# A change to a kernel

A Trainium2 kernel in raw Bass. Each change is traced through the code before it is run; then its result is given, and at the end why.

## The inputs

From the reference program:

~~~python
D_MODEL = 2048
BATCH = 1
SEQ = 256
DEPTH = 1
HEAD_DIM = 128
N_MIX_HEADS = D_MODEL // HEAD_DIM
NSA_HEADS = N_MIX_HEADS // 2
NSA_KV_GROUPS = 2
NSA_HPG = NSA_HEADS // NSA_KV_GROUPS
NSA_CMP_STRIDE = 16
NSA_CMP_LEN = 2 * NSA_CMP_STRIDE
NSA_SEL_BLOCK = 64
NSA_TOPN = 16
NSA_WINDOW = 512
NSA_FORCE_BONUS = 1.0e4
MOBA_HEADS = N_MIX_HEADS - NSA_HEADS
MOBA_BLOCK = 256
MOBA_TOPK = 3
Q_BLK = 64
MEM_LEN = 256
XA_HEADS = 4
XA_DIM = 128
PEER_HEADS = 8
PEER_NKEYS = 128
PEER_NEXPERTS = PEER_NKEYS * PEER_NKEYS
PEER_QDIM = 256
PEER_TOPK = 16
PEER_TOK_BLK = 128
DN_ALPHA = (2 * DEPTH) ** 0.25
DN_BETA = (8 * DEPTH) ** -0.25
LN_EPS = 1e-5
NSA_Q_COLS = NSA_HEADS * HEAD_DIM
NSA_KV_COLS = NSA_KV_GROUPS * HEAD_DIM
NSA_GATE_COLS = NSA_HEADS * 3
MOBA_COLS = MOBA_HEADS * HEAD_DIM
IN_SPLITS = [NSA_Q_COLS] + [NSA_KV_COLS] * 6 + [NSA_GATE_COLS] + [MOBA_COLS] * 3
IN_COLS = sum(IN_SPLITS)
kernel_name = 'nsa_moba_peer_deepnorm_hybrid'
def setup_inputs(seed: int = 0) -> dict:
    key = jax.random.key(seed)
    ks = jax.random.split(key, 24)
    nrm = lambda k, shape, s: jax.random.normal(k, shape, jnp.float32) * s
    L = DEPTH
    return {
        'x': nrm(ks[0], (BATCH, SEQ, D_MODEL), 1.0),
        'mem': nrm(ks[1], (BATCH, MEM_LEN, D_MODEL), 1.0),
        'w_in': nrm(ks[2], (L, D_MODEL, IN_COLS), D_MODEL ** -0.5),
        'cmp_pe_k': nrm(ks[3], (L, NSA_CMP_LEN, HEAD_DIM), 0.1),
        'cmp_w1_k': nrm(ks[4], (L, NSA_CMP_LEN, HEAD_DIM, HEAD_DIM), (NSA_CMP_LEN * HEAD_DIM) ** -0.5),
        'cmp_w2_k': nrm(ks[5], (L, HEAD_DIM, HEAD_DIM), HEAD_DIM ** -0.5),
        'cmp_pe_v': nrm(ks[6], (L, NSA_CMP_LEN, HEAD_DIM), 0.1),
        'cmp_w1_v': nrm(ks[7], (L, NSA_CMP_LEN, HEAD_DIM, HEAD_DIM), (NSA_CMP_LEN * HEAD_DIM) ** -0.5),
        'cmp_w2_v': nrm(ks[8], (L, HEAD_DIM, HEAD_DIM), HEAD_DIM ** -0.5),
        'w_out': nrm(ks[9], (L, NSA_Q_COLS + MOBA_COLS, D_MODEL), DN_BETA * (NSA_Q_COLS + MOBA_COLS) ** -0.5),
        'ln1_g': 1.0 + nrm(ks[10], (L, D_MODEL), 0.01),
        'ln1_b': nrm(ks[11], (L, D_MODEL), 0.01),
        'xa_wq': nrm(ks[12], (L, D_MODEL, XA_HEADS * XA_DIM), D_MODEL ** -0.5),
        'xa_wkv': nrm(ks[13], (L, D_MODEL, 2 * XA_HEADS * XA_DIM), D_MODEL ** -0.5),
        'xa_wo': nrm(ks[14], (L, XA_HEADS * XA_DIM, D_MODEL), DN_BETA * (XA_HEADS * XA_DIM) ** -0.5),
        'ln2_g': 1.0 + nrm(ks[15], (L, D_MODEL), 0.01),
        'ln2_b': nrm(ks[16], (L, D_MODEL), 0.01),
        'peer_wq': nrm(ks[17], (L, D_MODEL, PEER_HEADS * PEER_QDIM), D_MODEL ** -0.5),
        'peer_subkeys': nrm(ks[18], (L, PEER_HEADS, 2, PEER_NKEYS, PEER_QDIM // 2), (PEER_QDIM // 2) ** -0.5),
        'peer_u': nrm(ks[19], (L, PEER_NEXPERTS, D_MODEL), D_MODEL ** -0.5),
        'peer_v': nrm(ks[20], (L, PEER_NEXPERTS, D_MODEL), DN_BETA),
        'ln3_g': 1.0 + nrm(ks[21], (L, D_MODEL), 0.01),
        'ln3_b': nrm(ks[22], (L, D_MODEL), 0.01),
    }
def setup_inputs(seed=0):
    import zlib
    import numpy as np
    out = dict(_drawn_inputs(seed))
    spreads = {}
    factors = {'cmp_pe_k': 7.832, 'ln3_g': 5.529, 'ln3_b': 5.651}
    for name, (base, spread) in spreads.items():
        noise = np.random.default_rng([zlib.crc32(name.encode()), seed]).standard_normal(out[name].shape)
        drawn = base * np.exp(spread * noise) if base else spread * noise
        out[name] = __import__('jax').numpy.asarray(drawn.astype(out[name].dtype))
    for name, factor in factors.items():
        out[name] = (out[name] * factor).astype(out[name].dtype)
    return out
~~~

## The kernel

This version passes the check below. Parts that the changes do not touch are left out, as marked.

~~~python
from contextlib import ExitStack
import concourse.bass as bass
from concourse import mybir
F32 = mybir.dt.float32
F32R = mybir.dt.float32r
U32 = mybir.dt.uint32
ALU = mybir.AluOpType
ACT = mybir.ActivationFunctionType
AX_X = mybir.AxisListType.X
P = 128
T = 256
TT = T // P
D = 2048
KO = D // P
NQ = D // 512
HD = 128
NSA_H, MOBA_H, GROUPS = 8, 8, 2
CMP_STRIDE, CMP_LEN = 16, 32
N_CMP = T // CMP_STRIDE - 1
XA_H = 4
PEER_H, NKEYS, TOPK = 8, 128, 16
SCALE = float(HD) ** -0.5
ALPHA = 2.0 ** 0.25
EPS = 1e-5
# ... lines 25 to 38 left out
S_XO = 77
S_PQ = 81
# ... lines 41 to 49 left out
R = 4
AHEAD = R - 1
RP = 8
RV = 4
RH = 3
ND = 192
# ... lines 56 to 59 left out
N_NQ, N_GATE, N_MQK, N_XK, N_XQ, N_PQ, N_U = 8, 16, 17, 33, 37, 41, 57
B_KS, B_KW, B_NQ, B_MQ = 0, 2, 4, 12
# ... lines 62 to 65 left out
A_XO = A_H1 + XA_H
A_H2 = A_XO + 8
UNITS = 24
DEEP = 3
# ... lines 70 to 79 left out
class Steps:
    def __init__(self, eng, sem):
        self.eng, self.sem, self.n = eng, sem, 0
    def done(self, ins):
        ins.then_inc(self.sem, 1)
        self.n += 1
    def settle(self):
        self.eng.wait_ge(self.sem, self.n)
def build(nc, a):
    with ExitStack() as ctx:
        def sb(name, shape, dt=F32, c=ctx):
            return c.enter_context(nc.sbuf_tensor(name, shape, dt))
        def sem(name):
            return ctx.enter_context(nc.semaphore(name))
        bank = [ctx.enter_context(nc.psum_tensor(f"bank{i}", [P, 512], F32)) for i in range(8)]
        with ExitStack() as c0:
# ... lines 96 to 98 left out
            actT_hi = sb("actT_hi", [P, KO, T], F32R, c0)
            actT_lo = sb("actT_lo", [P, KO, T], F32R, c0)
# ... lines 101 to 109 left out
        ident = sb("ident", [P, P])
        stats = sb("stats", [P, TT, NQ, 6])
        mv2 = sb("mv2", [P, TT, 2])
        rstd = sb("rstd", [P, TT])
# ... lines 114 to 125 left out
        hres = sb("hres", [P, TT, D])
# ... lines 127 to 151 left out
        with ExitStack() as c1:
            gb = sb("gb", [P, 2, D], c=c1)
# ... lines 154 to 166 left out
        h2T = sb("h2T", [P, KO, ND])
# ... lines 168 to 218 left out
        landed = [sem(f"landed{r}") for r in range(R)]
        hi_ready = sem("hi_ready")
        lo_ready = sem("lo_ready")
        slots_done = sem("slots_done")
# ... lines 223 to 230 left out
        dve_nb = sem("dve_nb")
# ... lines 232 to 235 left out
        gb_landed = sem("gb_landed")
        subk_landed = sem("subk_landed")
        act_hi = sem("act_hi")
        act_lo = sem("act_lo")
        pool_step = sem("pool_step")
        consts = sem("consts")
        dve_step = sem("dve_step")
# ... lines 243 to 267 left out
        pv_done = sem("pv_done")
        var_ready = sem("var_ready")
        rstd_ready = sem("rstd_ready")
        ln_ready = sem("ln_ready")
        ht_done = sem("ht_done")
        xs_ready = sem("xs_ready")
        xm_ready = sem("xm_ready")
        xe_done = sem("xe_done")
        xp_ready = sem("xp_ready")
# ... lines 277 to 282 stand in the diff
        te_done = sem("te_done")
        pick_ready = sem("pick_ready")
        idx_psum = sem("idx_psum")
        idx_out = sem("idx_out")
        oh1_ready = sem("oh1_ready")
        oh2_ready = sem("oh2_ready")
        g_mm = sem("g_mm")
        g_out = sem("g_out")
        stage_out = [sem(f"stage_out{i}") for i in range(2)]
# ... lines 292 to 304 left out
        h2_ready = sem("h2_ready")
# ... lines 306 to 318 left out
        def _(sp):
# ... lines 320 to 324 left out
            with sp.Fori(0, rounds) as i:
                for r in range(R):
                    sp.wait_ge(lo_ready, i * R + (r + 1))
                    sp.dma_start(ring_raw[:, r, :], a["stream"][i * R + (R + r)]).then_inc(landed[r], 16)
            for s in range(R + rounds * R, S_U0):
                sp.wait_ge(lo_ready, s - R + 1)
                sp.dma_start(ring_raw[:, s % R, :], a["stream"][s]).then_inc(landed[s % R], 16)
            sp.wait_ge(lo_ready, S_U0)
            for x in range(RP):
                if x == R:
                    sp.wait_ge(slots_done, S_U0)
# ... lines 336 to 352 left out
            for j in range(NQ):
                sp.wait_ge(ln_ready, 16 + 2 * (j + 1))
                cols = slice(j * 512, (j + 1) * 512)
                sp.dma_start(a["out"].rearrange("(t p) d -> p t d", p=P)[:, :, cols], hres[:, :, cols]).then_inc(stored, 16)
            sp.wait_ge(stored, 16 * NQ)
        @block.gpsimd
        def _(pool):
# ... lines 360 to 377 left out
            for h in range(NSA_H):
                pool.tensor_scalar(distc[:, :, h, :], distc[:, :, h, :], SLOPES[2 * h], None, ALU.mult).then_inc(consts, 1)
            pool.wait_ge(act_lo, A_X)
            pool.dma_start(pe_raw[:], a["peT"]).then_inc(const_landed, 16)
            pool.dma_start(w2[:], a["w2"]).then_inc(const_landed, 16)
            for u in range(UNITS):
                pool.wait_ge(r_ready, u + 1)
                for t, (c0, c1) in enumerate(((0, P), (P, 384))):
                    pool.tensor_scalar(z[:, u % DEEP, c0:c1], z[:, u % DEEP, c0:c1], rr[:, u % DEEP, t:t + 1], None,
                                       ALU.mult).then_inc(p_ready, 1)
            pool.wait_ge(act_lo, A_MIX)
            pool.dma_start(hres[:], a["x"]).then_inc(res_landed, 16)
            pool.dma_start(mem_raw[:], a["memT"]).then_inc(mem_landed, 16)
            for k in range(2):
                if k:
                    pool.wait_ge(ln_ready, 8)
                for j, name in enumerate((f"ln{k + 1}_g", f"ln{k + 1}_b")):
                    pool.dma_start(gb[:, j, :], a[name].partition_broadcast(P)).then_inc(gb_landed, 16)
            pool.wait_ge(ln_ready, 16)
            pool.dma_start(subk[:], a["subkT"]).then_inc(subk_landed, 16)
            pool.iota(iota_row[:], [[1, P]], base=0, channel_multiplier=0, allow_small_or_imprecise_dtypes=True).then_inc(consts, 1)
            pool.wait_ge(slots_done, S_U0)
            for half in range(2):
                pool.dma_start(hrow[half * NS:(half + 1) * NS, :], hres[NS:P, 1, :]).then_inc(hrow_landed, 16)
# ... lines 402 to 419 left out
            for j, name in enumerate(("ln3_g", "ln3_b")):
                pool.dma_start(gb3[:, j, :], a[name].partition_broadcast(P)).then_inc(gb_landed, 16)
        @block.tensor
        def _(pe):
            PASSES = ((0, 0), (0, 1), (1, 0))
            ring = (ring_hi, ring_lo)
            act = (actT_hi, actT_lo)
            def block_slot(s, n, lap=None, fresh=None, tiles=(0, KO)):
                if tiles[0] == 0:
                    pe.wait_ge(lo_ready, s + 1 if lap is None else lap + (s + 1))
                for k in range(*tiles):
                    if fresh and k % 4 == 0:
                        pe.wait_ge(act_lo, fresh[k // 4])
                    for i, (w, x) in enumerate(PASSES):
                        last = pe.matmul(bank[n % 2][:, 0:T], ring[w][:, s % R, k * P:(k + 1) * P], act[x][:, k, :],
                                         start=(k == 0 and i == 0), stop=(k == KO - 1 and i == 2))
                if tiles[1] == KO:
                    last.then_inc(slots_done, 1)
            def row_slot(s, q, nq, outs, fresh=None):
                r = s % R
                pe.wait_ge(lo_ready, s + 1)
                if fresh:
                    pe.wait_ge(act_lo, fresh)
                for t in range(TT):
                    for j in range(4):
                        k = 4 * q + j
                        for n, (x, w) in enumerate(PASSES):
                            last = pe.matmul(outs[t][:, :], act[x][:, k, t * P:(t + 1) * P],
                                             ring[w][:, r, j * 512:(j + 1) * 512],
                                             start=(q == 0 and j == 0 and n == 0),
                                             stop=(q == nq - 1 and j == 3 and n == 2))
                last.then_inc(slots_done, 1)
            def pair(m):
                return bank[2 + 2 * (m % 2)], bank[3 + 2 * (m % 2)]
# ... lines 454 to 457 left out
            def compress(kv):
                out = bank[6 + kv]
                pe.wait_ge(blocks_lo, kv + 1)
                for half in range(2):
                    s = (S_W1K, S_W1V)[kv] + half
                    pe.wait_ge(lo_ready, s + 1)
                    for j in range(16):
# ... lines 465 to 468 left out
                        last = pe.matmul(out[:, 0:32], w[1], blocks_hl[:, l, 0, :], start=False, stop=(l == CMP_LEN - 1),
                                         skip_group_check=True)
                    last.then_inc(slots_done, 1)
# ... lines 472 to 485 left out
            for t in range(TT):
                last = pe.transpose(bank[7][:, t * P:(t + 1) * P], gateT[:, t * P:(t + 1) * P], ident[:])
            last.then_inc(gate_psum, 1)
            pe.wait_ge(kc_ready, 1)
            for t in range(TT):
                for h in range(NSA_H):
                    g = h // (NSA_H // GROUPS)
                    c = (t * NSA_H + h) * 16
                    last = pe.matmul(bank[6][:, c:c + 16], qkT[:, B_NQ + h, t * P:(t + 1) * P], kcT[:, 16 * g:16 * g + 16],
                                     start=True, stop=True)
            last.then_inc(sc_psum, 1)
# ... lines 497 to 503 left out
            for h in range(NSA_H):
                last = pe.matmul(bank[4 + h // 4][:, (h % 4) * P:(h % 4 + 1) * P], hid_m[:, h, :], w2[:, 1, :],
                                 start=True, stop=True)
                if h % 4 == 3:
                    last.then_inc(vc_psum, 1)
            pe.wait_ge(pc_ready, 1)
            for t in range(TT):
                last = pe.transpose(bank[7][:, t * P:(t + 1) * P], pc[:, t].rearrange("p h n -> p (h n)"), ident[:])
            last.then_inc(pct_psum, 1)
# ... lines 513 to 518 left out
            def turn(u):
# ... lines 520 to 522 left out
                for i in range(3):
                    last = pe.transpose(bank[6 + u % 2][:, i * P:(i + 1) * P], z[:, u % DEEP, i * P:(i + 1) * P], ident[:])
                last.then_inc(pt_done, 1)
# ... lines 526 to 567 left out
            for j in range(NQ):
                if j >= 2:
                    pe.wait_ge(dve_nb, 2 * (j - 1))
# ... lines 571 to 575 left out
            pe.wait_ge(dve_nb, 6)
            def turn_residual(kq, banks, ready):
                pe.wait_ge(ln_ready, ready)
                for t in range(TT):
                    for i in range(4):
                        k = 4 * kq + i
                        last = pe.transpose(bank[banks[t]][:, i * P:(i + 1) * P], hres[:, t, k * P:(k + 1) * P], ident[:])
                    last.then_inc(ht_done, 1)
            for q in range(4):
                row_slot(S_XV + q, q, 4, pair(7))
                if q == 0:
                    pe.wait_ge(dve_nb, 8)
                if q >= 2:
                    pe.wait_ge(act_lo, A_MEM + 2 * (q - 1))
                turn_residual(q, HT_BANKS[q % 2], 2 * (q + 1))
            for b in range(XA_H):
                pe.wait_ge(tb_out, N_XQ + b - 1)
                block_slot(S_XQ + b, N_XQ + b, fresh=[A_MEM + 2 * (q + 1) for q in range(4)] if b == 0 else None)
            pe.wait_ge(tb_out, N_PQ)
            pe.wait_ge(act_nb, 8)
            for h in range(XA_H):
                for t in range(TT):
                    last = pe.matmul(bank[2 + h][:, t * T:(t + 1) * T], xq[:, h, t * P:(t + 1) * P], xk[:, h, :],
                                     start=True, stop=True)
                last.then_inc(xs_ready, 1)
            for h in range(XA_H):
# ... lines 602 to 604 left out
                for kb in range(2):
                    for t in range(TT):
                        c = kb * T + t * P
                        last = pe.transpose(bank[6 + h % 2][:, c:c + P], xp[:, h, t * T + kb * P:t * T + kb * P + P], ident[:])
                last.then_inc(xt_done, 1)
                pe.wait_ge(xt_out, h + 1)
                if h >= 2:
                    pe.wait_ge(act_lo, A_H1 + h - 1)
                for kb in range(2):
                    last = pe.matmul(bank[h % 2][:, 0:T], xv[:, kb, h * HD:(h + 1) * HD], xpT[:, h % 2, kb * T:(kb + 1) * T],
# ... lines 615 to 632 stand in the diff
            for t in range(TT):
                for b in range(16):
                    last = pe.matmul(bank[4 * t + b // 4][:, (b % 4) * P:(b % 4 + 1) * P], pq[:, b, t * P:(t + 1) * P],
                                     subk[:, b, :], start=True, stop=True)
                last.then_inc(key_psum, 1)
            pe.wait_ge(key_out, 4)
            pe.wait_ge(h2_ready, 8)
            def early_slot(k, tiles=(0, KO)):
                if tiles[0] == 0:
                    pe.wait_ge(tb_out, N_U + k - 1)
                    pe.wait_ge(x_part[k % RP], 16 * (k // RP + 1))
                for ko in range(*tiles):
                    last = pe.matmul(bank[(N_U + k) % 2][:, 0:ND], experts[:, k % RP, ko * P:(ko + 1) * P], h2T[:, ko, :],
                                     start=(ko == 0), stop=(ko == KO - 1))
                if tiles[1] == KO:
                    last.then_inc(u_done, 1)
            for k in range(CHOICE_S - 1):
                early_slot(k)
            for t in range(TT):
                pe.wait_ge(pick_ready, t + 1)
                for c in range(3):
                    last = pe.transpose(bank[2 + t][:, c * P:(c + 1) * P], pick[:, t, c].rearrange("p h k -> p (h k)"), ident[:])
                last.then_inc(idx_psum, 1)
            early_slot(CHOICE_S - 1)
            for n in range(QUADS):
# ... lines 658 to 661 left out
                for j in range(QUAD):
                    last = pe.matmul(bank[4 + n % 4][:, j * P:(j + 1) * P], oh2[:, n % 2, j, :], oh1[:, n % 2, j, :],
                                     start=True, stop=True)
                last.then_inc(g_mm, 1)
# ... lines 666 to 676 left out
            for c in range(N_EARLY):
# ... lines 678 to 681 left out
                for j in V0_LAST if final else V0_FIRST:
# ... lines 683 to 687 left out
                    last = split_products(c % 8, hi[:, cols], lo[:, cols], [bank[b] for b in V0_BANKS[j]], c == 0, final)
                    if final and j != V0_LAST[-1]:
                        last.then_inc(v_bank, 1)
                last.then_inc(v_used, 1)
            def folded(j):
                pe.wait_ge(v_out, 4 + 2 * (NQ * (LATE_G - 1) + j + 1))
                if j >= 2:
                    pe.wait_ge(dve_nb, 16 + j - 1)
# ... lines 696 to 698 left out
            for g in range(LATE_G):
                for i in range(8):
# ... lines 701 to 708 left out
                    for ko in range(KO):
                        last = pe.matmul(bank[(N_U + c) % 2][:, 0:ND], tile[:, ko * P:(ko + 1) * P], h2T[:, ko, :],
                                         start=(ko == 0), stop=(ko == KO - 1))
                    last.then_inc(u_done, 1)
                if g == 0:
                    pe.wait_ge(c_out, NQ)
                for j in range(NQ):
                    pe.wait_ge(v_out, 4 + max(0, 2 * (NQ * g + j - 1)))
                    for half in range(2):
# ... lines 718 to 720 left out
                        for c4 in range(4):
# ... lines 722 to 724 left out
                            cols = slice(c4 * 512, (c4 + 1) * 512)
                            last = split_products(c, hi[:, cols], lo[:, cols], pair(j), c == 0, c == 7)
                        last.then_inc(v_used, 1)
# ... lines 728 to 731 left out
            folded(NQ - 1)
        @block.scalar
        def _(act):
            st = Steps(act, act_step)
            def high(s, lap=None):
                r, laps = s % R, 16 * (s // R + 1)
                act.wait_ge(landed[r], laps if lap is None else lap * (16 // R) + laps)
                if lap is not None:
                    act.wait_ge(slots_done, lap + (s - AHEAD))
# ... lines 741 to 749 stand in the diff
                    act.copy(dst(t), bank[2 + 2 * (m % 2) + t][:, :]).then_inc(act_nb, 1)
            def block_out(s, n, dst, scale=None, lap=None):
                act.wait_ge(slots_done, s + 1 if lap is None else lap + (s + 1))
                if scale is None:
                    ins = act.copy(dst, bank[n % 2][:, 0:T])
                else:
                    ins = act.mul(dst, bank[n % 2][:, 0:T], scale)
                ins.then_inc(tb_out, 1)
            for k in range(4):
                q = slice(4 * k, 4 * k + 4)
                act.wait_ge(x_landed[k], 16)
                act.copy(actT_hi[:, q, :], act_raw[:, q, :]).then_inc(act_hi, 1)
                if k < AHEAD:
                    high(k)
            for n in range(8):
                high(n + AHEAD)
                if n == 0:
                    act.wait_ge(act_lo, A_X)
                block_out(n, n, cmpT[:, n, 0:T] if n < 4 else qkT[:, n - 4, :])
            def blocks_high(kv):
                act.wait_ge(blocks_ready, kv + 1)
                act.copy(blocks_hl[:, :, 0, :], blocks[:]).then_inc(blocks_hi, 1)
            def hidden(kv):
                act.wait_ge(slots_done, (S_W1K, S_W1V)[kv] + 2)
                act.copy(hpart[:, kv, :], bank[6 + kv][:, 32:64]).then_inc(hid_part, 1)
# ... lines 775 to 777 left out
            for s in range(S_W1K, S_NQ):
                high(s + AHEAD)
            hidden(0)
            blocks_high(1)
            for b in range(NSA_H):
                high(S_NQ + b + AHEAD)
                block_out(S_NQ + b, N_NQ + b, qkT[:, B_NQ + b, :], SCALE)
            act.wait_ge(kc_psum, 1)
            act.copy(kcT[:], bank[6][:, 128:160]).then_inc(kc_ready, 1)
# ... lines 787 to 804 left out
            for b in range(2):
                act.wait_ge(vc_psum, b + 1)
                act.copy(vcm[:, 4 * b:4 * b + 4, :].rearrange("p h d -> p (h d)"), bank[4 + b][:, :]).then_inc(vc_ready, 1)
            act.wait_ge(pct_psum, 1)
            act.copy(pcT[:], bank[7][:, 0:T]).then_inc(pct_ready, 1)
# ... lines 810 to 815 left out
            def turned_out(u):
# ... lines 817 to 819 left out
                act.copy(pT[:, u % 2, :], bank[6 + u % 2][:, 0:384]).then_inc(pt_out, 1)
            def out_of_bank(u):
                h, i, kind = units[u][2], u // 3, u % 3
                if kind:
                    act.wait_ge(pv_done, u + 1)
                    act.copy(heads[:, h, :], bank[3 if kind == 2 else 2][:, 0:T]).then_inc(head_out, 1)
# ... lines 826 to 843 left out
            act.wait_ge(slots_done, S_WOUT)
            for k in range(4):
                q = slice(4 * k, 4 * k + 4)
                act.wait_ge(head_out, 16)
                act.copy(actT_hi[:, q, :], heads[:, q, :]).then_inc(act_hi, 1)
            for s in range(S_WOUT, S_XK):
                high(s + AHEAD)
                if s >= S_XK - 4:
                    k = s - (S_XK - 4)
                    q = slice(4 * k, 4 * k + 4)
                    act.wait_ge(mem_landed, 16)
                    act.wait_ge(slots_done, s + 1)
                    act.copy(actT_hi[:, q, :], mem_raw[:, q, :]).then_inc(act_hi, 1)
            high(S_XK + AHEAD)
            deviation(1)
            for b in range(XA_H):
                if b:
                    high(S_XK + b + AHEAD)
                block_out(S_XK + b, N_XK + b, xk[:, b, :])
            def residual_high(kq, first):
                for t in range(TT):
                    act.wait_ge(ht_done, first + 2 * kq + t + 1)
                    act.copy(actT_hi[:, 4 * kq:4 * kq + 4, t * P:(t + 1) * P],
                             bank[HT_BANKS[kq % 2][t]][:].rearrange("p (k t) -> p k t", k=4)).then_inc(act_hi, 1)
            for q in range(4):
                high(S_XV + q + AHEAD)
                act.wait_ge(slots_done, S_XV + q + 1)
                residual_high(q, 0)
            rows_out(S_XV + 3, 7, lambda t: xv[:, t, :])
            for b in range(XA_H):
                high(S_XQ + b + AHEAD)
                block_out(S_XQ + b, N_XQ + b, xq[:, b, :])
            for h in range(XA_H):
                act.wait_ge(xm_ready, h + 1)
                for t in range(TT):
                    act.activation(xp[:, h, t * T:(t + 1) * T], bank[2 + h][:, t * T:(t + 1) * T], ACT.Exp,
                                   bias=xm[:, h, t:t + 1], scale=SCALE, accum_out=xr[:, h, t:t + 1]).then_inc(xe_done, 1)
            for h in range(XA_H):
                act.wait_ge(xt_done, h + 1)
                if h >= 2:
                    act.wait_ge(xo_done, h - 1)
# ... lines 885 to 900 stand in the diff
                block_out(S_PQ + b, N_PQ + b, pq[:, b, :])
            act.wait_ge(key_psum, 1)
            for i in range(4):
                act.copy(sc[:, 4 * i:4 * i + 4, :].rearrange("p b k -> p (b k)"), bank[i][:, :]).then_inc(key_out, 1)
            def early_activation(k):
                act.wait_ge(u_done, k + 1)
                act.activation(early_chunk(k), bank[(N_U + k) % 2][:, 0:ND], ACT.Gelu_apprx_tanh).then_inc(tb_out, 1)
            for k in range(CHOICE_S):
                early_activation(k)
# ... lines 910 to 913 left out
                if k == CHOICE_S - 2:
                    for t in range(TT):
                        act.wait_ge(idx_psum, t + 1)
                        act.copy(idxT[:, :, t * P:(t + 1) * P],
                                 bank[2 + t][:, 0:384].rearrange("p (c t) -> p c t", c=3)).then_inc(idx_out, 1)
            for n in range(QUADS):
# ... lines 920 to 924 left out
                act.copy(stage[:, b, :, q4 * QUAD:(q4 + 1) * QUAD],
# ... lines 926 to 935 left out
            def v_high(m):
# ... lines 937 to 942 left out
                act.copy(v_split(m)[0], tile).then_inc(v_hi, 1)
            def w_high(c):
# ... lines 945 to 947 left out
                act.copy(w_split[:, c % 8, 0:ND], wt[:, c % 2, :]).then_inc(w_hi, 1)
# ... lines 949 to 967 left out
            for n, j in enumerate(V0_LAST):
                if n < NQ - 1:
# ... lines 970 to 972 left out
                act.copy(accC[:, j * 512:(j + 1) * 512], bank[V0_BANKS[j][1]][:, :]).then_inc(c_out, 1)
            for g in range(EARLY_G, GROUPS_P):
                for i in range(8):
# ... lines 976 to 978 left out
                    act.activation(ga[:, i % 2, :], bank[(N_U + i) % 2][:, 0:ND], ACT.Gelu_apprx_tanh).then_inc(tb_out, 1)
                    if i:
                        w_high(c - 1)
                    if 3 <= i < 3 + RH:
                        v_high(8 * g + i - 3)
                w_high(8 * g + 7)
                for i in range(8):
                    if i + RH < 8:
                        v_high(8 * g + i + RH)
# ... lines 988 to 994 stand in the diff
            def low(s, lap=None):
                r = s % R
                dve.wait_ge(hi_ready, s + 1 if lap is None else lap + (s + 1))
                dve.tensor_tensor(ring_lo[:, r, :], ring_raw[:, r, :], ring_hi[:, r, :].bitcast(F32),
                                  ALU.subtract).then_inc(lo_ready, 1)
            def part(ap, src):
                return dve.tensor_tensor(ap[1], src, ap[0].bitcast(F32), ALU.subtract)
            for k in range(4):
                q = slice(4 * k, 4 * k + 4)
                dve.wait_ge(act_hi, k + 1)
                part((actT_hi[:, q, :], actT_lo[:, q, :]), act_raw[:, q, :]).then_inc(act_lo, 1)
                if k < AHEAD:
                    low(k)
            dve.wait_ge(act_lo, A_X)
            st.done(dve.memset(cmpT[:, :, T:], 0.0))
            for s in range(4):
                low(s + AHEAD)
            def blocks_sum(kv):
                dve.wait_ge(const_landed, 32)
                for g in range(GROUPS):
                    src = cmpT[:, 2 * kv + g, 0:CW]
                    windows = bass.AP(src.tensor, src.offset, [src.ap[0], [1, CMP_LEN], [CMP_STRIDE, 16]])
                    ins = dve.tensor_tensor(blocks[:, :, 16 * g:16 * g + 16], windows,
                                            pe_raw[:, kv, :].unsqueeze(2).broadcast_to([P, CMP_LEN, 16]), ALU.add)
                    st.done(ins)
                st.settle()
                dve.sem_inc(blocks_ready, 1)
            def blocks_low(kv):
                dve.wait_ge(blocks_hi, kv + 1)
                part((blocks_hl[:, :, 0, :], blocks_hl[:, :, 1, :]), blocks[:]).then_inc(blocks_lo, 1)
            def hidden_sum(kv):
                dve.wait_ge(hid_part, kv + 1)
                dve.tensor_tensor(hpart[:, kv, :], hpart[:, kv, :], bank[6 + kv][:, 0:32], ALU.add).then_inc(hid_sum, 1)
# ... lines 1028 to 1067 left out
            dve.tensor_tensor(thn(zc), thn(zc), wide(mc), ALU.subtract).then_inc(zc_ready, 1)
# ... lines 1069 to 1086 left out
            def biased(u):
# ... lines 1088 to 1092 left out
                dve.scalar_tensor_tensor(out=z[:, u % DEEP, :], in0=dist[:], scalar=slope, in1=bank[4 + u % 2][:, 0:384],
                                         op0=ALU.mult, op1=ALU.add).then_inc(z_done, 1)
# ... lines 1095 to 1110 left out
            def moba_blocks(upto):
                nonlocal done
                while done < min(upto, 2 * MOBA_H):
                    low(S_MQK + done + AHEAD)
# ... lines 1115 to 1125 left out
            def add_rows(s, bank0, j, scale, nb, stat):
                for t in range(TT):
                    h = hres[:, t, j * 512:(j + 1) * 512]
                    dve.scalar_tensor_tensor(out=h, in0=h, scalar=scale, in1=bank[bank0 + t][:, :], op0=ALU.mult,
                                             op1=ALU.add).then_inc(dve_nb, 1)
                if stat:
                    dve.wait_ge(dve_nb, nb)
                    for t in range(TT):
                        st.done(dve.bn_stats(stats[:, t, j, :], hres[:, t, j * 512:(j + 1) * 512]))
            def norm(gains, n, meanwhile=()):
                spare = list(meanwhile)
                st.settle()
                for t in range(TT):
                    st.done(dve.bn_aggr(mv2[:, t, :], stats[:, t].rearrange("p j c -> p (j c)")))
                st.settle()
                st.done(dve.tensor_scalar(rstd[:], mv2[:, :, 1], EPS, None, ALU.add))
                st.settle()
                dve.reciprocal(rstd[:], rstd[:]).then_inc(var_ready, 1)
# ... lines 1144 to 1152 stand in the diff
                        for t in range(TT):
                            st.done(dve.scalar_tensor_tensor(out=hres[:, t, c], in0=hres[:, t, c], scalar=mv2[:, t, 0:1],
                                                             in1=gains[:, 0, c], op0=ALU.subtract, op1=ALU.mult))
                    if j:
                        c = slice((j - 1) * 512, j * 512)
                        dve.wait_ge(dve_step, marked)
                        for t in range(TT):
                            dve.scalar_tensor_tensor(out=hres[:, t, c], in0=hres[:, t, c], scalar=rstd[:, t:t + 1],
                                                     in1=gains[:, 1, c], op0=ALU.mult, op1=ALU.add).then_inc(ln_ready, 1)
                    if spare and j == 2:
                        spare.pop(0)()
            def add_folded(j):
                h = hres[:, 1, j * 512:(j + 1) * 512]
                dve.wait_ge(back_ready, j + 1)
                dve.scalar_tensor_tensor(out=h, in0=h, scalar=ALPHA, in1=bank[6 + j % 2][:, :], op0=ALU.mult,
                                         op1=ALU.add).then_inc(dve_nb, 1)
                dve.wait_ge(dve_nb, 16 + j + 1)
                st.done(dve.bn_stats(stats[:, 1, j, :], h))
# ... lines 1171 to 1178 stand in the diff
            for k in range(4):
                q = slice(4 * k, 4 * k + 4)
                dve.wait_ge(act_hi, A_X + k + 1)
                part((actT_hi[:, q, :], actT_lo[:, q, :]), heads[:, q, :]).then_inc(act_lo, 1)
            for j in range(NQ):
                for q in range(4):
                    s = S_WOUT + 4 * j + q
                    low(s + AHEAD)
                    if j == NQ - 1:
                        k = slice(4 * q, 4 * q + 4)
                        dve.wait_ge(act_hi, A_MIX + q + 1)
                        part((actT_hi[:, k, :], actT_lo[:, k, :]), mem_raw[:, k, :]).then_inc(act_lo, 1)
                dve.wait_ge(slots_done, s + 1)
                dve.wait_ge(res_landed, 16)
                add_rows(s, 2 + 2 * ((3 + j) % 2), j, ALPHA, 2 * (j + 1), True)
            norm(gb, 1, [lambda: low(S_XK + AHEAD), lambda: low(S_XK + 1 + AHEAD)])
            for s in range(S_XK + 2, S_XV):
                low(s + AHEAD)
            for q in range(4):
                low(S_XV + q + AHEAD)
                residual_low(q, A_MEM)
            for s in range(S_XQ, S_XO):
                low(s + AHEAD)
            for h in range(XA_H):
                dve.wait_ge(xs_ready, h + 1)
                st.done(dve.tensor_reduce(xm[:, h, :], bank[2 + h][:].rearrange("p (t k) -> p t k", t=TT), AX_X, ALU.max))
                st.settle()
                dve.tensor_scalar(xm[:, h, :], xm[:, h, :], -SCALE, None, ALU.mult).then_inc(xm_ready, 1)
            for h in range(XA_H):
                dve.wait_ge(xe_done, 2 * (h + 1))
                st.done(dve.reciprocal(xr[:, h, :], xr[:, h, :]))
                st.settle()
                for t in range(TT):
                    dve.tensor_scalar(xp[:, h, t * T:(t + 1) * T], xp[:, h, t * T:(t + 1) * T], xr[:, h, t:t + 1], None,
                                      ALU.mult).then_inc(xp_ready, 1)
# ... lines 1214 to 1229 stand in the diff
                st.settle()
                for b in range(n):
                    st.done(dve.max_index(index(b, 0), top(b, 0), values(b)))
                for b in range(n):
                    st.done(dve.match_replace(values(b), top(b, 0), values(b), TAKEN))
                st.settle()
                for b in range(n):
                    st.done(dve.max(top(b, 1), values(b)))
                st.settle()
                for b in range(n):
                    st.done(dve.max_index(index(b, 1), top(b, 1), values(b)))
                st.settle()
            for t in (1, 0):
# ... lines 1243 to 1248 left out
                st.done(dve.tensor_tensor(cand, halves[:, :, 0, :].unsqueeze(3).broadcast_to(SQUARES),
                                          halves[:, :, 1, :].unsqueeze(2).broadcast_to(SQUARES), ALU.add))
                st.settle()
# ... lines 1252 to 1257 left out
                st.settle()
                st.done(dve.tensor_copy(tjf[:], tji[:]))
                spread = lambda ap: ap.unsqueeze(2).broadcast_to([P, PEER_H, TOPK])
                dve.tensor_tensor(tv[:, t], tv[:, t], spread(gsum[:, t]), ALU.subtract).then_inc(tv_ready, 1)
                st.settle()
# ... lines 1263 to 1285 left out
            for t in range(TT):
                dve.tensor_tensor(pick[:, t, 2], pick[:, t, 2], spread(gsum[:, t]), ALU.mult).then_inc(pick_ready, 1)
# ... lines 1288 to 1290 left out
            def gathered(n):
# ... lines 1292 to 1294 left out
                if n == GATHERS:
                    dve.wait_ge(wpair_gelu, 1)
                    dve.wait_ge(gpair_landed, 32)
                    dve.tensor_tensor(wpair[:], wpair[:], gpair[:], ALU.mult).then_inc(wpair_ready, 1)
# ... lines 1299 to 1330 left out
            def v_low(m):
                hi, lo = v_split(m)
                dve.wait_ge(v_hi, m + 1)
                dve.tensor_tensor(lo, raw_slot(v_slot(m))[0], hi.bitcast(F32), ALU.subtract).then_inc(v_lo, 1)
            def gated(src, c):
# ... lines 1336 to 1340 left out
                dve.tensor_tensor(staged(wt[:, c % 2, :]), staged(src), gbuf[:, c // 4 % 2, :, c % 4, :],
                                  ALU.mult).then_inc(wt_ready, 1)
            def w_low(c):
# ... lines 1344 to 1346 left out
                dve.tensor_tensor(w[:, 2 * P:3 * P], whole[:, 0:P], w[:, 0:P].bitcast(F32), ALU.subtract).then_inc(w_ready, 1)
            def gather_experts(g, j):
# ... lines 1349 to 1351 left out
                dve.wait_ge(v_out, 4 + max(0, 2 * (NQ * (g - EARLY_G - 1) + j + 1)))
                dve.tensor_tensor(hres[:, 0, cols], hres[:, 0, cols], bank[outs[0]][:, :], ALU.add).then_inc(v_out, 1)
                dve.tensor_tensor(accC[:, cols], accC[:, cols], bank[outs[1]][:, :], ALU.add).then_inc(v_out, 1)
# ... lines 1355 to 1373 left out
            for n, j in enumerate(V0_LAST):
                if n < NQ - 1:
# ... lines 1376 to 1378 left out
                h = hres[:, 0, j * 512:(j + 1) * 512]
                dve.scalar_tensor_tensor(out=h, in0=h, scalar=ALPHA, in1=bank[V0_BANKS[j][0]][:, :], op0=ALU.mult,
                                         op1=ALU.add).then_inc(v_out, 1)
            dve.wait_ge(c_out, NQ)
            for g in range(EARLY_G, GROUPS_P):
# ... lines 1384 to 1395 left out
                for i in range(8):
                    if i % 2:
                        j = i // 2
                        gather_experts(g, j)
                        if last_group:
                            dve.wait_ge(v_out, 4 + 2 * (NQ * (LATE_G - 1) + j) + 1)
                            st.done(dve.bn_stats(stats[:, 0, j, :], hres[:, 0, j * 512:(j + 1) * 512]))
                            if j:
                                add_folded(j - 1)
                    if i + RH < 8:
                        v_low(8 * g + i + RH)
                    gathers(before + IN_LATE_U + (IN_LATE - IN_LATE_U) * (i + 1) // 8)
# ... lines 1408 to 1413 stand in the diff
def causal_units():
    units = []
    for h in range(NSA_H):
        g = h // (NSA_H // GROUPS)
        units.append((B_NQ + h, B_KS + g, h, g * HD))
        units.append((B_NQ + h, B_KW + g, h, 256 + g * HD))
        units.append((B_MQ + 2 * h, B_MQ + 2 * h + 1, NSA_H + h, 512 + h * HD))
    return units
def lay_out(x):
# ... lines 1423 to 1445 left out
    stream[S_XQ:S_XO] = columns(f["xa_wq"][0])
    stream[S_XO:S_PQ] = rows(f["xa_wo"][0])
# ... lines 1448 to 1456 left out
    turned = lambda z: np.ascontiguousarray(z[0].T.reshape(KO, P, T).transpose(1, 0, 2))
# ... lines 1458 to 1479 left out
~~~

## The check

Each version is built for the chip and then run in the instruction-level simulator with its race detector on. The run must end, and the outputs must be finite and agree with the reference within bounds. A version can fail by a data race, a semaphore race, a deadlock, NaN or inf, wrong values, a read of memory that it has not written, or a refusal by the build. The simulator fills memory that was never written with NaN and refuses most reads of bytes that still belong to an earlier tile. The race detector takes semaphore waits and drains, with what follows from them, as order. Queue order serves between TensorE's matmuls and transposes, except in the row-tile case below; on another engine it does not order a compute instruction's write after an earlier compute instruction's read, whatever the distance. It also counts as data races, when nothing orders them, two engines on one PSUM bank and 32-partition quadrant, reads included; two matmuls from different row tiles of one tiling mode into one bank and quadrant; and two Pool instructions in which different Q7 cores both read or both write the same 16 partitions, the cores being counted from each operand's start partition. A wait on an engine's compute instruction covers its earlier compute instructions. Most reads of SBUF or PSUM bytes last written under another tensor's name are refused, padding included.

## Change 1, to the kernel above

~~~diff
--- before.py
+++ after.py
@@ -277,6 +277,7 @@
         xt_done = sem("xt_done")
         xt_out = sem("xt_out")
         xo_done = sem("xo_done")
+        xo_first = sem("xo_first")
         key_psum = sem("key_psum")
         key_out = sem("key_out")
         tv_ready = sem("tv_ready")
@@ -615,18 +616,27 @@
                                      start=(kb == 0), stop=(kb == 1))
                 last.then_inc(xo_done, 1)
             pe.wait_ge(act_lo, A_XO)
-            for j in range(NQ):
-                if j >= 2:
-                    pe.wait_ge(dve_nb, 8 + 2 * (j - 1))
-                row_slot(S_XO + j, 0, 1, pair(8 + j))
-            for q in range(4):
-                if q >= 2:
-                    pe.wait_ge(act_lo, A_XO + 2 * (q - 1))
-                    pe.wait_ge(h2_ready, 2 * (q - 1))
-                turn_residual(q, HT_BANKS[q % 2], 8 + 2 * (q + 1))
+            for t in range(TT):
+                for j in range(NQ):
+                    r = (S_XO + j) % R
+                    if t == 0:
+                        pe.wait_ge(lo_ready, S_XO + j + 1)
+                    for i in range(4):
+                        for n, (x, w) in enumerate(PASSES):
+                            last = pe.matmul(bank[XO_BANKS[t][j]][:, :], act[x][:, i, t * P:(t + 1) * P],
+                                             ring[w][:, r, i * 512:(i + 1) * 512], start=(i == 0 and n == 0),
+                                             stop=(i == 3 and n == 2))
+                    last.then_inc(slots_done if t else xo_first, 1)
+            for t in range(TT):
+                for q in range(4):
+                    pe.wait_ge(ln_ready, 8 + 4 * t + q + 1)
+                    for i in range(4):
+                        k = 4 * q + i
+                        last = pe.transpose(bank[XO_BANKS[t][q]][:, i * P:(i + 1) * P], hres[:, t, k * P:(k + 1) * P], ident[:])
+                    last.then_inc(ht_done, 1)
             for b in range(16):
                 pe.wait_ge(tb_out, N_PQ + b - 1)
-                block_slot(S_PQ + b, N_PQ + b, fresh=[A_XO + 2 * (q + 1) for q in range(4)] if b == 0 else None)
+                block_slot(S_PQ + b, N_PQ + b, fresh=[A_XO + 4 + max(q + 1, 2) for q in range(4)] if b == 0 else None)
             pe.wait_ge(tb_out, N_U)
             pe.wait_ge(dve_nb, 16)
             pe.wait_ge(subk_landed, 16)
@@ -741,9 +751,9 @@
                 elif s >= R:
                     act.wait_ge(slots_done, s - AHEAD)
                 act.copy(ring_hi[:, r, :], ring_raw[:, r, :]).then_inc(hi_ready, 1)
-            def deviation(n):
+            def deviation(n, t=slice(0, TT)):
                 act.wait_ge(var_ready, n)
-                act.activation(rstd[:], rstd[:], ACT.Sqrt).then_inc(rstd_ready, 1)
+                act.activation(rstd[:, t], rstd[:, t], ACT.Sqrt).then_inc(rstd_ready, 1)
             def rows_out(s, m, dst):
                 act.wait_ge(slots_done, s + 1)
                 for t in range(TT):
@@ -885,16 +895,24 @@
                 act.copy(xpT[:, h % 2, :], bank[6 + h % 2][:, :]).then_inc(xt_out, 1)
                 act.wait_ge(xo_done, h + 1)
                 act.copy(actT_hi[:, h, :], bank[h % 2][:, 0:T]).then_inc(act_hi, 1)
-            for j in range(NQ):
+            high(S_XO + AHEAD)
+            deviation(2, slice(0, 1))
+            for j in range(1, NQ):
                 high(S_XO + j + AHEAD)
-            deviation(2)
+            def turned_high(t, q):
+                n = (P, ND - P)[t]
+                act.wait_ge(ht_done, 8 + 4 * t + q + 1)
+                turned = bank[XO_BANKS[t][q]][:].rearrange("p (k t) -> p k t", k=4)
+                act.copy(actT_hi[:, 4 * q:4 * q + 4, t * P:(t + 1) * P], turned).then_inc(act_hi, 1)
+                act.copy(h2T[:, 4 * q:4 * q + 4, t * P:t * P + n], turned[:, :, 0:n]).then_inc(h2_ready, 1)
             act.wait_ge(slots_done, S_PQ)
+            turned_high(0, 0)
+            turned_high(0, 1)
+            deviation(3, slice(1, 2))
+            turned_high(0, 2)
+            turned_high(0, 3)
             for q in range(4):
-                for t, n in ((0, P), (1, ND - P)):
-                    act.wait_ge(ht_done, 8 + 2 * q + t + 1)
-                    turned = bank[HT_BANKS[q % 2][t]][:].rearrange("p (k t) -> p k t", k=4)
-                    act.copy(actT_hi[:, 4 * q:4 * q + 4, t * P:(t + 1) * P], turned).then_inc(act_hi, 1)
-                    act.copy(h2T[:, 4 * q:4 * q + 4, t * P:t * P + n], turned[:, :, 0:n]).then_inc(h2_ready, 1)
+                turned_high(1, q)
             for b in range(16):
                 if b + AHEAD < 16:
                     high(S_PQ + b + AHEAD)
@@ -988,7 +1006,7 @@
                 if g == GELU_G:
                     act.wait_ge(row_used, GATHERS)
                     act.activation(wpair[:], apair[:], ACT.Gelu_apprx_tanh).then_inc(wpair_gelu, 1)
-            deviation(3)
+            deviation(4)
         @block.vector
         def _(dve):
             st = Steps(dve, dve_step)
@@ -1144,9 +1162,10 @@
                 if spare:
                     spare.pop(0)()
                 dve.wait_ge(gb_landed, 32 * n)
+                turn = n if n == 1 else n + 1
                 for j in range(NQ + 1):
                     if j == 1:
-                        dve.wait_ge(rstd_ready, n)
+                        dve.wait_ge(rstd_ready, turn)
                     marked = st.n
                     if j < NQ:
                         c = slice(j * 512, (j + 1) * 512)
@@ -1171,8 +1190,6 @@
             def residual_low(kq, hi_first):
                 for t in range(TT):
                     dve.wait_ge(act_hi, hi_first + 2 * kq + t + 1)
-                    if hi_first == A_XO:
-                        dve.wait_ge(h2_ready, 2 * kq + t + 1)
                     sl = (slice(None), slice(4 * kq, 4 * kq + 4), slice(t * P, (t + 1) * P))
                     part((actT_hi[sl], actT_lo[sl]),
                          bank[HT_BANKS[kq % 2][t]][:].rearrange("p (k t) -> p k t", k=4)).then_inc(act_lo, 1)
@@ -1214,16 +1231,57 @@
             for h in range(XA_H):
                 dve.wait_ge(act_hi, A_H1 + h + 1)
                 part((actT_hi[:, h, :], actT_lo[:, h, :]), bank[h % 2][:, 0:T]).then_inc(act_lo, 1)
+            def add_half(t, j):
+                dve.wait_ge(slots_done if t else xo_first, S_XO + j + 1 if t else j + 1)
+                h = hres[:, t, j * 512:(j + 1) * 512]
+                dve.scalar_tensor_tensor(out=h, in0=h, scalar=ALPHA, in1=bank[XO_BANKS[t][j]][:, :], op0=ALU.mult,
+                                         op1=ALU.add).then_inc(dve_nb, 1)
+                dve.wait_ge(dve_nb, 8 + 4 * t + j + 1)
+                st.done(dve.bn_stats(stats[:, t, j, :], h))
+            def half_variance(t):
+                st.settle()
+                st.done(dve.bn_aggr(mv2[:, t, :], stats[:, t].rearrange("p j c -> p (j c)")))
+                st.settle()
+                st.done(dve.tensor_scalar(rstd[:, t:t + 1], mv2[:, t, 1:2], EPS, None, ALU.add))
+                st.settle()
+                dve.reciprocal(rstd[:, t:t + 1], rstd[:, t:t + 1]).then_inc(var_ready, 1)
+            def half_norm(t):
+                dve.wait_ge(gb_landed, 64)
+                for j in range(NQ + 1):
+                    marked = st.n
+                    if j < NQ:
+                        h = hres[:, t, j * 512:(j + 1) * 512]
+                        st.done(dve.scalar_tensor_tensor(out=h, in0=h, scalar=mv2[:, t, 0:1], in1=gb[:, 0, j * 512:(j + 1) * 512],
+                                                         op0=ALU.subtract, op1=ALU.mult))
+                    if j:
+                        h = hres[:, t, (j - 1) * 512:j * 512]
+                        dve.wait_ge(dve_step, marked)
+                        dve.wait_ge(rstd_ready, 2 + t)
+                        dve.scalar_tensor_tensor(out=h, in0=h, scalar=rstd[:, t:t + 1], in1=gb[:, 1, (j - 1) * 512:j * 512],
+                                                 op0=ALU.mult, op1=ALU.add).then_inc(ln_ready, 1)
+            def half_low(t, q):
+                dve.wait_ge(act_hi, A_XO + 4 * t + q + 1)
+                dve.wait_ge(h2_ready, 4 * t + q + 1)
+                sl = (slice(None), slice(4 * q, 4 * q + 4), slice(t * P, (t + 1) * P))
+                part((actT_hi[sl], actT_lo[sl]),
+                     bank[XO_BANKS[t][q]][:].rearrange("p (k t) -> p k t", k=4)).then_inc(act_lo, 1)
+            low(S_XO + AHEAD)
             for j in range(NQ):
-                s = S_XO + j
-                low(s + AHEAD)
-                dve.wait_ge(slots_done, s + 1)
-                add_rows(s, 2 + 2 * (j % 2), j, ALPHA, 8 + 2 * (j + 1), True)
-            norm(gb, 2)
-            for q in range(4):
-                residual_low(q, A_XO)
-            for b in range(16 - AHEAD):
-                low(S_PQ + b + AHEAD)
+                add_half(0, j)
+            half_variance(0)
+            add_half(1, 0)
+            half_norm(0)
+            add_half(1, 1)
+            low(S_PQ)
+            add_half(1, 2)
+            add_half(1, 3)
+            half_variance(1)
+            half_norm(1)
+            for t in range(TT):
+                for q in range(4):
+                    half_low(t, q)
+            for b in range(1, 16):
+                low(S_PQ + b)
             def best16(n, values, top, index):
                 for b in range(n):
                     st.done(dve.max(top(b, 0), values(b)))
@@ -1408,6 +1466,7 @@
             add_folded(NQ - 1)
             norm(gb3, 3)
 HT_BANKS = ((6, 7), (2, 3))
+XO_BANKS = ((2, 3, 4, 5), (0, 1, 6, 7))
 V0_BANKS = ((2, 3), (4, 5), (6, 7), (0, 1))
 V0_FIRST = (0, 1, 2, 3)
 V0_LAST = (3, 0, 1, 2)
~~~

### Trace

1. Hunks in order.
 - New semaphore `xo_first`.
 - PE output projection: four ring slots (77 to 80) run for t=0 into banks 2,3,4,5, then for t=1 into banks 0,1,6,7. The t=0 pass counts `xo_first`, the t=1 pass `slots_done`. Transposes become t-major into the same banks, and the `fresh` counts change.
 - `deviation` takes a column slice of `rstd`.
 - ACT: `high(80)`, deviation(2), `high(81..83)`, then `turned_high` in t-major order around deviation(3). The tail uses deviation(4).
 - DVE `norm` waits on `turn`; `residual_low` drops its `h2_ready` wait.
 - DVE gains `add_half`, `half_variance`, `half_norm`, `half_low`, and its `low` calls move.
 - `XO_BANKS` is added.

2. Are all low parts still produced once and in order? The earlier loop over XQ ends with `low(79)`. The new code gives `low(80)`, `low(S_PQ)` = 81, then `low(S_PQ + b)` for b=1..15, i.e. 82..96. ACT gives high 80, 81, 82, 83, then 84..96 in the b loop. Both sequences are complete and ordered.

3. Can the ring be overwritten while PE reads it? Slot 81 uses r=1, as slot 77 does. `high(81)` waits `slots_done` 78, which PE raises only after t=1, j=0, the second and last use of slot 77. `low(81)` waits `hi_ready` 82, so it follows. The SP load of raw slot 81 waits `lo_ready` 78, and only the raw copy is replaced. Slots 82 and 83 wait for 79 and 80. No early overwrite appears.

4. Is there a cycle?
 - PE t=0, j=3 needs `lo_ready` 81. DVE `low(80)` precedes every `add_half`, and ACT `high(80)` needs `slots_done` 77, already reached.
 - DVE adds four t=0 quarters on `xo_first` 1..4, then gives `var_ready` 2. ACT gives `rstd_ready` 2. `add_half(1,0)` needs `slots_done` 78, and PE's t=1 pass waits on nothing new.
 - `low(81)` needs ACT past deviation(2), whose variance was issued before. Raw slot 81 waits only for 78 lows.
 - `turned_high(0,1)` needs `ht_done` 10, from `ln_ready` 10 in `half_norm(0)`. Deviation(3) needs `var_ready` 3, issued before `half_norm(1)`. `ln_ready` 13..16 then feed the t=1 transposes.
 - `high(84)` comes after all turned copies, and `low(84)` after all `half_low` calls. PE slot 81 needs only `lo_ready` 82. The cycle suspicion closes.

5. PSUM before the projection. `pe.wait_ge(act_lo, A_XO)` means that DVE finished the last read of banks 0 and 1, after ACT's copies through `act_hi`. Banks 6 and 7 were copied before `xt_out`, which PE awaited. Banks 2..5 were read by the maxima and by Exp; DVE's `part` calls come after its waits on `xe_done` 2..8, so `act_lo` A_XO covers those readers.

6. PSUM afterwards. The t=0 transpose q writes bank 2+q at `ln_ready` 9+q, after all `add_half(0,*)`. The t=1 transposes start at `ln_ready` 13, after all `add_half(1,*)`. ACT reads a bank twice, then `half_low` waits `h2_ready` 4t+q+1 before reading it, so two readers never meet.
 Slot 81 writes bank 41%2=1, also used by t=1, q=1. Its first `fresh` is A_XO+4+max(1,2)=A_XO+6, which is `half_low(1,1)`. The next counts are 6, 7, 8. The next block writes bank 0, already drained at count 5. The `max` closes this hazard.

7. Activation overwrite. `actT_hi` tiles 0..3 are read by both projection passes. ACT waits `slots_done` 81 before the first turned copy, and DVE's low writes follow `act_hi`. Counts: A_XO+8 is A_H2, as before.

8. Statistics and normalisation. `dve_nb` runs 9..12 for t=0 and 13..16 for t=1, matching `8 + 4 * t + j + 1`. `half_variance` settles between `bn_stats`, `bn_aggr`, add and reciprocal. Column slices keep deviation(2) and the t=1 work on different bytes. In `half_norm`, iteration j waits `marked`, covering the gain write of quarter j-1. `rstd_ready` 2 and 3 match the two deviations. `norm(gb3, 3)` waits turn 4, with deviation(4) on `var_ready` 4. `gb_landed` 64 is correct. Scalars are `[P,1]`, and each DVE op has at most one PSUM tensor.

9. Does `h2T` share bytes with `gb`? `gb` is taken in scope `c1`, and `h2T` is allocated after that scope ends. `gb` is 16384 bytes per partition and `h2T` is 16·192·4=12288. In the old order, quarter 0 of `h2T` was written after `ln_ready` 9 or 10 while DVE still had gain quarters to read. The new order writes `h2T` for t=0 while `half_norm(1)` must still read all of `gb`, so an overlap would be a data race. Lines 154 to 166 decide what lies between them and are left out. The old overlap in time is consistent with disjoint bytes. It would also be consistent with a shared base, since 3072-byte quarters trail the gain reads there. The printed lines do not settle the address.

10. Other consumers. Pool loads `subk` at `ln_ready` 16, now after both halves; the total is unchanged. The `h2_ready` 8 wait on PE still means all eight copies. `hres` quarters are transposed only after their second affine op. Semaphore increments for each name come from one engine.

11. Weighing: every printed count, bank and wait closes. The riskiest new access is the reuse of bank 1 by slot 81, closed by `max(q + 1, 2)`. The remaining doubt is the unprinted placement of `h2T` against `gb`, which would give a data race. The forecast is a pass, with that doubt priced in.

Verdict before the run: it passes the check (chance of passing: 64 in 100).

### Result

The version passed the check. It also gave the right result on a Trainium2 chip.

## Why change 1 passed

A near version failed with a data race:

~~~text
PsumBankConflict: PSUM bank conflict (core 0): PE WRITE(bank1) and the earlier Activation READ(bank1) both use PSUM bank 1, partitions 0-31, and nothing orders them: the earlier instruction is Activation instruction #288 and engine PE is only synchronized with Activation instructions through #282.
Prior Instruction I-11839 : ACT TensorCopy out=[dt.float32@h2T_set+2432:[[3072, 128], [192, 4], [1, 64]]] in=[dt.float32@bank1_set:[[512, 128], [128, 4], [1, 64]]]  update:S[h2_ready]++1
[cut]
~~~

From that version to this one:

~~~diff
--- before.py
+++ after.py
@@ -637,5 +637,5 @@
             for b in range(16):
                 pe.wait_ge(tb_out, N_PQ + b - 1)
-                block_slot(S_PQ + b, N_PQ + b, fresh=[A_XO + 4 + q + 1 for q in range(4)] if b == 0 else None)
+                block_slot(S_PQ + b, N_PQ + b, fresh=[A_XO + 4 + max(q + 1, 2) for q in range(4)] if b == 0 else None)
             pe.wait_ge(tb_out, N_U)
             pe.wait_ge(dve_nb, 16)
@@ -1467,5 +1467,5 @@
             norm(gb3, 3)
 HT_BANKS = ((6, 7), (2, 3))
-XO_BANKS = ((2, 3, 4, 5), (6, 7, 0, 1))
+XO_BANKS = ((2, 3, 4, 5), (0, 1, 6, 7))
 V0_BANKS = ((2, 3), (4, 5), (6, 7), (0, 1))
 V0_FIRST = (0, 1, 2, 3)
~~~

The tightest spot is the first query block after the turned residual. `block_slot(S_PQ + b, N_PQ + b, ...)` at b=0 writes `bank[41 % 2]`, bank 1. In this version bank 1 holds the t=1, q=1 transposes. `max(q + 1, 2)` makes the first wait `act_lo` A_XO+6, raised by `half_low(1, 1)`. That call first waits `h2_ready` 6, so both ACT copies and the DVE read of bank 1 are finished. Block b=1 writes bank 0, whose q=0 data was drained at A_XO+5.

In the near version bank 1 held t=1, q=3, and the first wait was A_XO+5, which is `half_low(1, 0)`. The message names an ACT read of bank1 into `h2T_set+2432`. 2432 is 12·192+128, so it is the q=3, t=1 copy. PE was synchronized through #282 and the read is #288. With two ACT copies per quarter, six instructions is exactly quarters 1 to 3. Both edits matter: with only the banks changed, A_XO+5 would still leave q=1 in bank 1 unread (not run); with only the `max`, q=3 would still be there (not run).

The rule that two engines on one bank and quadrant must be ordered comes from the check and the message. The Trainium skill's PSUM page gives the same hazard on the chip.

The trace in hindsight. Step 6 decided it, and its counts hold: the four waits are A_XO+6, 6, 7, 8. Step 4 is false where it says slot 81 "needs only `lo_ready` 82": `block_slot` also waits `act_lo` A_XO+6 there. No cycle follows, since the `half_low` calls and the turned copies they need come before `low(82)` and `high(84)`. Step 9 is false in "after `ln_ready` 9 or 10": `turn_residual` waited for 10 before either t. Step 9 rested on left-out lines for the placement of `h2T` against `gb`. The clean race check shows no unordered overlap in the built layout, though not the addresses.

To carry over. When PSUM banks are reassigned before a block that reuses them by parity, compute the bank of the first reusing matmul and check that its first wait covers the last reader of that bank's own quarter, not merely the data it consumes.
